# A change to a kernel

A Trainium2 kernel in raw Bass. Each change is traced through the code before it is run; then its result is given, and at the end why.

## The inputs

From the reference program:

~~~python
D_MODEL = 1024
BATCH = 1
SEQ = 512
DEPTH = 1
HEAD_DIM = 128
MIX_WIDTH = D_MODEL
GDN_WIDTH = MIX_WIDTH // 2
RET_WIDTH = MIX_WIDTH - GDN_WIDTH
GDN_HEADS = GDN_WIDTH // HEAD_DIM
RET_HEADS = RET_WIDTH // HEAD_DIM
SHORT_CONV = 4
FFN_CONV = 3
D_FF = ((8 * D_MODEL // 3 + 255) // 256) * 256
CHUNK = 64
RET_ROPE_BASE = 10000.0
EPS = 1e-6
IN_SPLITS = (GDN_WIDTH, GDN_WIDTH, GDN_WIDTH, GDN_WIDTH, GDN_HEADS, GDN_HEADS,
             RET_WIDTH, RET_WIDTH, RET_WIDTH, RET_WIDTH)
IN_COLS = 4 * GDN_WIDTH + 2 * GDN_HEADS + 4 * RET_WIDTH
DEPTH_2 = 2
HEAD_DIM_2 = 64
Q_HEADS = 8
KV_HEADS = 2
GROUP = Q_HEADS // KV_HEADS
ATTN_WIDTH = Q_HEADS * HEAD_DIM_2
KV_WIDTH = KV_HEADS * HEAD_DIM_2
WINDOW = 128
BLOCK = 128
POOL_WIDTH = D_MODEL - ATTN_WIDTH
POOL_WINDOWS = (2, 4, 8, 16)
POOL_GROUPS = len(POOL_WINDOWS)
POOL_GC = POOL_WIDTH // POOL_GROUPS
EVEN_IN = ATTN_WIDTH + 2 * KV_WIDTH + ATTN_WIDTH + POOL_WIDTH + POOL_WIDTH
CONV_WIDTH = D_MODEL
CONV_K = 31
def setup_inputs(seed=0):
    out = dict(first_inputs(seed))
    for name, value in second_inputs(seed + 1).items():
        if name != "x":
            out[name + "_2"] = value
    return out
def setup_inputs(seed=0):
    import zlib
    import numpy as np
    out = dict(_drawn_inputs(seed))
    spreads = {}
    factors = {'gdn_norm_w': 4.504, 'mlp_norm_w': 2.939, 'a_sinks_2': 3.802, 'c_ln_b_2': 4.766}
    for name, (base, spread) in spreads.items():
        noise = np.random.default_rng([zlib.crc32(name.encode()), seed]).standard_normal(out[name].shape)
        drawn = base * np.exp(spread * noise) if base else spread * noise
        out[name] = __import__('jax').numpy.asarray(drawn.astype(out[name].dtype))
    for name, factor in factors.items():
        out[name] = (out[name] * factor).astype(out[name].dtype)
    return out
~~~

## The kernel

This version passes the check below. Parts that the changes do not touch are left out, as marked.

~~~python
import math
from contextlib import ExitStack
import numpy as np
import concourse.bass as bass
from concourse import mybir
P = 128
S = 512
D = 1024
KT = D // P
NB = S // P
H = 4
GW = H * P
IN_COLS = 8 * GW + 2 * H
DFF = 2816
FT = DFF // P
EPS = 1e-6
EVEN_IN = 2304
QH = 8
HD2 = 64
CK = 31
NEG = -1e30
F32 = mybir.dt.float32
F32R = mybir.dt.float32r
ACT = mybir.ActivationFunctionType
ALU = mybir.AluOpType
AX = mybir.AxisListType
MUL, ADD, SUB = ALU.mult, ALU.add, ALU.subtract
VECS = [("attn_norm_w", 8), ("mlp_norm_w", 8), ("final_norm_w", 8), ("pre0", 8), ("pre1", 8),
        ("post0", 8), ("post1", 8), ("pool_scale", 4), ("dw_b", 8), ("ln_g", 8), ("ln_b", 8),
        ("gdn_norm_w", 1)]
VEC_AT, _n = {}, 0
for _name, _rows in VECS:
    VEC_AT[_name] = _n
    _n += _rows
NVEC = _n
U1, U2, U3, U4, U5, U6, U7, U8 = 0, 32, 40, 84, 108, 126, 134, 158
UNITS = 166
# ... lines 38 to 44 stand in the diff
WIDE = (12, U8, U8 + 4)
def unit_half(n):
    for q in QUADS:
        if 0 <= n - 2 * q < 8:
            return q + (n - 2 * q) % 4, (n - 2 * q) // 4
    return n // 2, n % 2
def halves_when_done(u):
    for q in QUADS:
        if 0 <= u - q < 4:
            return 2 * q + 5 + u - q
    for q in WIDE:
        if 0 <= u - q < 4:
            return 2 * q + 8
    return 2 * u + 2
def wide(u):
    return any(0 <= u - q < 4 for q in WIDE)
def split_when_free(p):
    return 4 * p - 2 if 2 * (p - 2) in QUADS else 4 * (p - 1)
def loads_before(p):
    n = 0
    for q in range(p % 2, p + 1, 2):
        n += 3 if U6 <= 2 * q < U7 else 2
# ... lines 67 to 69 left out
def build(nc, a, const, out):
    ctx = ExitStack()
    with ctx:
# ... lines 73 to 81 left out
        AR = 65536
        G = 204800
        IDENT = at("ident", [P, P], F32, G)
        ONES = at("ones", [P, P], F32, G + 512)
# ... lines 86 to 93 left out
        KQ = at("kq", [P, H, 2, S], F32, AR)
# ... lines 95 to 98 left out
        GT = at("gates", [P, 8, S], F32, AR + 32768)
        M = at("m", [P, NB * H, P], F32, AR + 32768)
# ... lines 101 to 108 left out
        RR = at("rr", [P, H, S], F32, AR + 73728)
# ... lines 110 to 145 left out
        ACTS = at("mlp_act", [P, FT, 2, S], F32R, AR + 49152)
# ... lines 147 to 176 left out
        DG = at("tap_diag", [P, sum(PE_TAPS), P], F32, AR + 16384)
# ... lines 178 to 182 left out
        PS = ctx.enter_context(nc.psum_tensor("ps", [P, 8, S], F32))
        MX = PS[:, 4:8, :]
# ... lines 185 to 187 left out
        bank_free = sem("bank_free")
        op_src, op_hi, op_lo = sem("op_src"), sem("op_hi"), sem("op_lo")
        sq_ready, acc_done = sem("sq_ready"), sem("acc_done")
        stat_filled, rstd_ready = sem("stat_filled"), sem("rstd_ready")
        dchain, achain, gchain = sem("dve_step"), sem("act_step"), sem("pool_step")
# ... lines 193 to 206 left out
        g_filled, m_ready, qk_filled = sem("g_filled"), sem("m_ready"), sem("qk_filled")
# ... lines 208 to 214 left out
        rsq_ready, rssq_filled, rr_ready = sem("ret_sq"), sem("ret_ssq_filled"), sem("ret_rstd")
        tok_filled, tokv_ready, tokk_ready = sem("tok_filled"), sem("tok_v_ready"), sem("tok_k_ready")
# ... lines 217 to 219 left out
        so_filled, o_ready, s_ready = sem("so_filled"), sem("gdn_o_ready"), sem("state_ready")
        gate_done = sem("gate_silu")
# ... lines 222 to 227 left out
        ff_prod, ff_hi, ff_lo = sem("ff_product"), sem("ff_hi"), sem("ff_lo")
# ... lines 229 to 245 left out
        def _(sp):
# ... lines 247 to 326 left out
            for p in range(U5 // 2, U6 // 2):
                free_slot(p)
                j = p - U5 // 2
# ... lines 330 to 337 left out
                if j == 0:
                    sp.wait_ge(half_done, 2 * U5)
# ... lines 340 to 346 left out
            for p in range(U6 // 2, U7 // 2):
                free_slot(p)
                c0 = (p - U6 // 2) * 256
# ... lines 350 to 355 left out
            for p in range(U7 // 2, U7 // 2 + 8):
                free_slot(p)
                j = p - U7 // 2
                pair(p, p % 2, w7, (j // 2) * 256 + (j % 2) * D)
                if j == 2:
                    sp.wait_ge(op_src, 40)
                    sp.dma_start(WPOST[:, :], a["post_norm_2"][1:2, :].broadcast_to([P, D])) \
                        .then_inc(wpost_in, 16)
            for p in range(U7 // 2 + 8, U8 // 2):
                free_slot(p)
                pair(p, p % 2, w7, 2 * D + (p - U7 // 2 - 8) * 256)
# ... lines 367 to 377 left out
        def half_k(n):
            u = unit_half(n)[0]
            return 3 if U4 <= u < U5 and ((u - U4) // 2) % 3 == 2 else 4
        def by_heads(n):
            u = unit_half(n)[0]
            return U5 <= u < U5 + 4 or U5 + 6 <= u < U5 + 10
# ... lines 384 to 397 left out
        def _(gp):
# ... lines 399 to 408 left out
            nc.gpsimd.memset(ONES[:, :], 1.0).then_inc(ones_ready, 1)
# ... lines 410 to 425 left out
            gp.wait_ge(m_ready, 1)
# ... lines 427 to 440 left out
            for u in range(U4, UNITS):
                unit(u)
                k = u - U7 - 2
                if 0 <= k < KT:
                    if k == 0:
                        gp.wait_ge(half_done, 2 * U7)
                        gp.wait_ge(par_ready, 4)
                    n0, n1 = sum(PE_TAPS[:k]), sum(PE_TAPS[:k + 1])
# ... lines 449 to 451 left out
                                            .broadcast_to([P, n1 - n0, P]), MUL).then_inc(diag_ready, 1)
        @block.scalar
        def _(act):
            steps = [0]
            def step(ins):
                steps[0] += 1
                ins.then_inc(achain, 1)
                act.wait_ge(achain, steps[0])
            def split_hi(n, i=None):
                p = unit_half(n)[0] // 2
                if n >= UNITS * 2:
                    return
                if i is None:
                    act.wait_ge(raw_in[p % 2], 16 * loads_before(p))
                    if n >= 4:
                        act.wait_ge(half_done, n - 3)
                else:
                    act.wait_ge(raw_in[p % 2], i * 32 + 16 * loads_before(p))
                    act.wait_ge(half_done, i * 8 + n - 3)
                nc.scalar.activation(ring_half(WH, n), raw_half(n), ACT.Copy).then_inc(w_hi, 1)
# ... lines 472 to 480 stand in the diff
                if k >= 2:
                    if st == 6:
                        act.wait_ge(ln_added, k - 1)
                    else:
                        act.wait_ge(acc_done, 8 * acc_round(st) + k - 1)
                nc.scalar.activation(dst, src, ACT.Square).then_inc(sq_ready, 1)
            def stat(st):
                if st == 6:
                    act.wait_ge(ln_added, KT)
                else:
                    act.wait_ge(stat_filled, acc_round(st) + 1)
                step(nc.scalar.activation(RSTD[:, :], PS[:, 6 if st == 6 else 7, :], ACT.Ln,
                                          bias=CB[:, 0:1], scale=1.0 / D))
                nc.scalar.activation(RSTD[:, :], RSTD[:, :], ACT.Exp, scale=-0.5).then_inc(rstd_ready, 1)
            act.wait_ge(par_ready, 1)
            act.wait_ge(ones_ready, 5)
            for k in range(KT):
                act.wait_ge(op_src, k + 1)
                operand_hi(SC[:, k % 2, :], XA[:, k, 0, :], vec("attn_norm_w", k))
                square(0, k, SC[:, k % 2, :], SC[:, 2 + k % 2, :])
                if k % 2 == 1 and k < 7:
                    split_hi(k // 2)
            def tile_silu(u):
                act.wait_ge(conv_ready, u + 1)
                d = KQ[:, u % 4, u // 4, :] if u < 8 else V[:, u - 8, :]
                nc.scalar.activation(d, d, ACT.Silu).then_inc(silu_done, 1)
            def values(c):
                act.wait_ge(tok_filled, 2 * c + 2)
                for h in range(H):
                    nc.scalar.activation(VB[:, h, :], PS[:, 5, h * P:(h + 1) * P], ACT.Copy,
                                         scale=BETA[:, 4 * c + h:4 * c + h + 1]).then_inc(tokv_ready, 1)
# ... lines 512 to 515 left out
            def outputs(c):
                act.wait_ge(so_filled, 2 * c + 1)
                nc.scalar.activation(KQ[:, :, 1, c * P:(c + 1) * P],
                                     PS[:, 6, :].rearrange("p (h i) -> p h i", h=H), ACT.Copy) \
                    .then_inc(o_ready, 1)
# ... lines 521 to 528 left out
            def ret_norm(r):
                act.wait_ge(rssq_filled, r + 1)
                rr = RR[:, 2 * r:2 * r + 2, :]
                step(nc.scalar.activation(rr, MX[:, 0:2, :], ACT.Ln, bias=CB[:, 0:1], scale=1.0 / P))
                nc.scalar.activation(rr, rr, ACT.Exp, scale=-0.5).then_inc(rr_ready, 1)
            for u in range(U1, U2):
# ... lines 535 to 539 left out
                if u == 12:
                    act.wait_ge(silu_done, 8)
                    nc.scalar.activation(SQ4[:, :, :], KQ[:, :, 0, :], ACT.Square).then_inc(sqk, 1)
# ... lines 543 to 550 left out
                    nc.scalar.activation(SQ4[:, :, :], KQ[:, :, 1, :], ACT.Square).then_inc(sqk, 1)
# ... lines 552 to 557 left out
                if u == 14:
# ... lines 559 to 566 left out
                    nc.scalar.activation(M[:, :, :], M[:, :, :], ACT.Exp, scale=-1.0).then_inc(dexp, 1)
# ... lines 568 to 575 left out
                if u == 25:
                    act.wait_ge(ro_ready, 4)
                    nc.scalar.activation(RR[:, :, :], RV[:, :, :, :].rearrange("p h b i -> p h (b i)"),
                                         ACT.Square).then_inc(rsq_ready, 1)
                    ret_norm(0)
                if u == 26:
                    new_values(0)
                    values(1)
                    outputs(0)
                if u == 27:
                    weights_t(1)
                    ret_norm(1)
                if u == 28:
                    new_values(1)
                    values(2)
                    outputs(1)
                if u == 29:
                    act.wait_ge(bank_free, M1 + 28)
                    nc.scalar.activation(GT[:, 0:4, :], GT[:, 0:4, :], ACT.Silu).then_inc(gate_done, 1)
                    weights_t(2)
                if u == 30:
                    new_values(2)
                    values(3)
                    outputs(2)
                if u == 31:
# ... lines 601 to 618 stand in the diff
            def from_residual(k):
                act.wait_ge(bank_free, M2 + k + 1)
                operand_hi(RES[:, k, :], XB[:, k, 0, :], vec("mlp_norm_w", k))
                square(1, k, RES[:, k, :], SQ2[:, k % 2, :])
            for u in range(U2, U3):
                k = u - U2
                splits(u)
                act.wait_ge(xt_filled, 8 + k + 1)
                if k >= 2:
                    act.wait_ge(bank_free, M2 + k - 1)
                nc.scalar.activation(XT2[:, k % 2, :], PS[:, 4 + k % 4, :], ACT.Copy).then_inc(xt_taken, 1)
                if k >= 1:
                    from_residual(k - 1)
            from_residual(KT - 1)
            stat(1)
            with act.Fori(0, 11) as i:
                for j in range(4):
                    split_hi(2 * (U3 + j) + 3, i)
                    split_hi(2 * (U3 + j) + 4, i)
                    if j < 2:
                        act.wait_ge(ff_conv, i * 2 + j + 1)
                        nc.scalar.activation(CF[:, j, :], CF[:, j, :], ACT.Silu).then_inc(ff_silu, 1)
                    else:
                        act.wait_ge(ff_prod, i * 2 + j - 1)
                        nc.scalar.activation(ACTS[:, bass.ds(i * 2 + (j - 2), 1), 0, :]
                                             .rearrange("p a s -> p (a s)"), PRODF[:, j - 2, :], ACT.Copy) \
                            .then_inc(ff_hi, 1)
            for u in range(U4, U5 + 1):
                if u > U4 and (u - U4) % 6 == 0:
                    for k in (2 * ((u - U4) // 6) - 2, 2 * ((u - U4) // 6) - 1):
                        act.wait_ge(bank_free, M4 + k + 1)
# ... lines 650 to 658 stand in the diff
            def probs(j):
                act.wait_ge(sc_ready, j + 1)
                lo = P if j < 2 else 0
                for t in range(4):
                    nc.scalar.activation(SB[:, j % 2, t, lo:256], SB[:, j % 2, t, lo:256], ACT.Exp,
                                         bias=AS[:, 1, t:t + 1], accum_out=AS[:, 2, t:t + 1]) \
                        .then_inc(p_exp, 1)
                nc.scalar.activation(AS[:, 3, 0:4], AS[:, 3, 0:4], ACT.Exp).then_inc(p_exp, 1)
            for u in range(U5, U6):
                splits(u)
                if u == U5:
                    stat(3)
                j = u - (U5 + 6)
                if j == 0:
                    act.wait_ge(vt_filled, 1)
                    nc.scalar.activation(VS[:, :, :], PS[:, 7, :].rearrange("p (b d) -> p b d", b=NB),
                                         ACT.Copy).then_inc(vt_ready, 1)
                if 1 <= j <= 8:
                    act.wait_ge(pt_filled, j)
                    lo = 1 if j - 1 < 2 else 0
# ... lines 679 to 681 left out
                if 0 <= j < 8:
                    probs(j)
                if 1 <= j <= 8:
                    b, kv = (j - 1) // 2, (j - 1) % 2
                    act.wait_ge(ov_filled, j)
                    nc.scalar.activation(MIXF[kv * HD2:(kv + 1) * HD2, 0:4, b * P:(b + 1) * P],
                                         PS[kv * HD2:(kv + 1) * HD2, 6, :]
                                         .rearrange("p (t i) -> p t i", t=4), ACT.Copy).then_inc(ov_taken, 1)
                if j == 9:
                    act.wait_ge(py_filled, 1)
                    for g in range(4):
                        nc.scalar.activation(PL[:, g, :], MX[:, g, :], ACT.Copy,
                                             scale=vec("pool_scale", g)).then_inc(py_taken, 1)
                    act.wait_ge(bank_free, M5 + 10)
                    nc.scalar.activation(GA[:, :, :], GA[:, :, :], ACT.Silu).then_inc(gate_done, 1)
                if j == 10:
                    for t in range(4):
                        act.wait_ge(op_src, 24 + t + 1)
                        operand_hi(MIXF[:, t, :], XB[:, t, 0, :], 1.0)
                if j >= 9:
# ... lines 702 to 724 stand in the diff
            stat(5)
            for u in range(U7, U8):
                splits(u)
                j = u - U7
                if j < 16 and j % 4 >= 2:
                    act.wait_ge(bank_free, M7 + j + 1)
                    nc.scalar.activation(ABUF[:, j % 4, :], ABUF[:, j % 4, :], ACT.Sigmoid) \
                        .then_inc(sig_done, 1)
            split_hi(2 * U8 + 3)
            for k in range(KT):
                act.wait_ge(bank_free, M7 + 16 + k + 1)
                nc.scalar.activation(GT3[:, k, :], GT3[:, k, :], ACT.Silu).then_inc(gate_done, 1)
            for k in range(KT):
                act.wait_ge(cm_taken, k + 1)
                square(6, k, CV[:, k, :], CT[:, k % 2, :])
            stat(6)
            for k in range(KT + 1):
                if k < KT:
                    act.wait_ge(ln_in, k + 1)
                    nc.scalar.activation(CV[:, k, :], CV[:, k, :], ACT.Silu, bias=vec("ln_b", k)) \
                        .then_inc(ln_done, 1)
                if k >= 1:
                    act.wait_ge(op_src, 40 + k)
                    operand_hi(CV[:, k - 1, :], XB[:, k - 1, 0, :], 1.0)
                if k >= 2:
                    split_hi(2 * U8 + k + 2)
# ... lines 751 to 755 left out
            def squares_by_token(g):
                for b in range(NB):
# ... lines 758 to 763 left out
                    nc.scalar.activation(CT[:, b % 2, :], PS[:, (M8 + b) % 4, :], ACT.Square,
# ... lines 765 to 767 left out
            split_hi(2 * U8 + 11)
            squares_by_token(0)
            for k in range(4):
                split_hi(2 * U8 + 12 + k)
# ... lines 772 to 777 left out
        def _(dve):
# ... lines 779 to 799 left out
            MX16 = MX.rearrange("p b (h i) -> p (b h) i", h=H)
# ... lines 801 to 810 left out
            for k in range(KT + 1):
                if k < KT:
# ... lines 813 to 815 left out
                    v.tensor_copy(SC[:, k % 2, :], PS[:, 4 + k % 4, :]).then_inc(op_src, 1)
                if k >= 1:
                    q = k - 1
                    dve.wait_ge(op_src, q + 1)
                    operand_lo(q, SC[:, q % 2, :], XA[:, q, 1, :], XA[:, q, 0, :], vec("attn_norm_w", q))
                    accumulate(0, q, SC[:, 2 + q % 2, :])
            def conv_tile(u):
                t = {0: 4, 1: 0, 2: 8}[u // 4] + u % 4
                d = KQ[:, u % 4, u // 4, :] if u < 8 else V[:, u - 8, :]
                x = PAD[:, u % 2, :]
                v.tensor_tensor(x[:, 3:3 + S], PS[:, u % 4, :], RSTD[:, :], MUL).then_inc(bank_free, 1)
                dve.wait_ge(bank_free, u + 1)
# ... lines 828 to 834 left out
            def rotate_tile(u):
# ... lines 836 to 840 left out
                v.stream_shuffle(SC[:, u % 2, :], PS[:, u % 4, :], SWAP).then_inc(bank_free, 1)
                dve.wait_ge(bank_free, u + 1)
# ... lines 843 to 869 left out
            def keys(c):
# ... lines 871 to 876 left out
                v.tensor_tensor(KD[:, :, :], kt, KDC[:, 4 * c:4 * c + 4].unsqueeze(2)
                                .broadcast_to([P, H, P]), MUL).then_inc(tokk_ready, 1)
                if c > 0:
                    v.tensor_tensor(QD[:, :, :], KQ[:, :, 1, c * P:(c + 1) * P],
# ... lines 881 to 892 left out
            for u in range(U1, U2):
# ... lines 894 to 907 left out
                if u == 12:
# ... lines 909 to 914 left out
                                                op0=MUL, op1=MUL))
                    step(v.tensor_scalar(SPB, SPB, 1.0, None, ADD))
                    v.reciprocal(BETA, SPB).then_inc(gb_ready, 1)
                    v.tensor_tensor(T[:, :, :], UPPER.unsqueeze(1).broadcast_to([P, 16, P]), lastdim(GG), MUL) \
                        .then_inc(gu_ready, 1)
                    dve.wait_ge(r4_ready, 1)
                    v.tensor_tensor(KQ[:, :, 0, :], KQ[:, :, 0, :], R4[:, :, :], MUL).then_inc(kq_normed, 1)
                if u == 13:
                    dve.wait_ge(gc_filled, 1)
                    v.tensor_copy(GC, PS[:, 4, 0:16]).then_inc(gc_ready, 1)
                    dve.wait_ge(r4_ready, 2)
                    v.tensor_tensor(KQ[:, :, 1, :], KQ[:, :, 1, :], R4[:, :, :], MUL).then_inc(kq_normed, 1)
                if u == 14:
                    dve.wait_ge(eb_ready, 1)
                    step(v.scalar_tensor_tensor(out=BEN, in0=BETA, scalar=-1.0, in1=EGC, op0=MUL, op1=MUL))
                    dve.wait_ge(eb_ready, 2)
                    v.tensor_tensor(TT[:, :, :], MX16, lastdim(GC), SUB).then_inc(x1_ready, 1)
                    dve.wait_ge(x1_ready, 1)
                    v.tensor_scalar(T[:, :, :], TT[:, :, :], 0.0, None, ALU.min).then_inc(dmm_ready, 1)
                    v.tensor_scalar(M[:, :, :], TT[:, :, :], 0.0, None, ALU.max).then_inc(dmm_ready, 1)
# ... lines 935 to 943 stand in the diff
                    dve.wait_ge(qk_filled, 1)
                    v.tensor_tensor(QKT[:, :, :], MX16, T[:, :, :], MUL).then_inc(qkt_ready, 1)
                    dve.wait_ge(qkt_ready, 1)
                    dve.wait_ge(m_ready, 1)
                    step(v.tensor_tensor(T[:, :, :], M[:, :, :], PAIRM.unsqueeze(1).broadcast_to([P, 16, P]), MUL))
                    v.scalar_tensor_tensor(out=T[:, :, :], in0=T[:, :, :], scalar=-1.0,
                                           in1=IDENT[:, :].unsqueeze(1).broadcast_to([P, 16, P]),
                                           op0=MUL, op1=ADD).then_inc(t2_ready, 1)
                if 18 <= u <= 23:
                    level(u - 18)
                if u in RET_GAP:
                    ret_scores(RET_GAP.index(u))
                if u in (24, 26, 28, 30):
                    keys((u - 24) // 2)
                if not 12 <= u < 15:
                    tile_done(u)
                if u == 0:
                    dve.wait_ge(rstd_ready, 1)
                if u < 12:
                    conv_tile(u)
                elif u < 15:
                    pass
                elif u == 15:
                    dve.wait_ge(rcol_ready, 1)
# ... lines 968 to 973 stand in the diff
                    v.tensor_tensor(GT[:, u - 24, :], PS[:, u % 4, :], RSTD[:, :], MUL).then_inc(bank_free, 1)
                if u == 1:
                    dve.wait_ge(c2_in, 96)
                    v.tensor_copy(ABH[:, :, :], ABR[:, :, :]).then_inc(ab_split, 1)
                    dve.wait_ge(ab_split, 1)
                    v.tensor_tensor(ABL[:, :, :], ABR[:, :, :], f32(ABH[:, :, :]), SUB).then_inc(ab_split, 1)
                    v.tensor_tensor(CS[:, 0, :], CS[:, 0, :], RSTD[:, :], MUL)
                    step(v.tensor_tensor(CS[:, 1, :], CS[:, 1, :], RSTD[:, :], MUL))
                if u == 30:
                    dve.wait_ge(rr_ready, 2)
                    for h in range(H):
                        o = RV[:, h, :, :].rearrange("p b i -> p (b i)")
                        step(v.tensor_tensor(o, o, RR[:, h, :], MUL))
                        if h == 0:
                            dve.wait_ge(gate_done, 1)
                        v.tensor_tensor(o, o, GT[:, h, :], MUL).then_inc(op_src, 1)
            for h in range(H):
                operand_lo(8 + h, RV[:, h, :, :].rearrange("p b i -> p (b i)"), XA[:, h, 1, :], XA[:, h, 0, :])
            dve.wait_ge(rr_ready, 3)
            for h in range(H + 1):
                if h < H:
                    o = KQ[:, h, 1, :]
                    step(v.scalar_tensor_tensor(out=o, in0=o, scalar=vec("gdn_norm_w"), in1=RR[:, h, :],
                                                op0=MUL, op1=MUL))
                    if h == 0:
                        dve.wait_ge(gate_done, 2)
                    v.tensor_tensor(o, o, GT[:, 4 + h, :], MUL).then_inc(op_src, 1)
                if h >= 1:
                    operand_lo(12 + h - 1, KQ[:, h - 1, 1, :], XA[:, 3 + h, 1, :], XA[:, 3 + h, 0, :])
# ... lines 1003 to 1005 left out
            for k in range(KT):
                tile_done(U2 + k)
                dve.wait_ge(xt_taken, k + 1)
                v.tensor_tensor(RES[:, k, :], PS[:, (M2 + k) % 4, :], XT2[:, k % 2, :], ADD) \
                    .then_inc(bank_free, 1)
                if k >= 1:
                    after_residual(k - 1)
            dve.wait_ge(bank_free, M2 + KT)
# ... lines 1014 to 1019 left out
            with dve.Fori(0, 11) as i:
                late[0] = i * PER
                for j in range(4):
# ... lines 1023 to 1025 left out
                    t = i * 2 + (j % 2 + FT * (j // 2))
                    w = [MCW[:, q, bass.ds(t, 1)] for q in range(3)]
                    v.tensor_tensor(x[:, 3:3 + S], PS[:, j, :], RSTD[:, :], MUL).then_inc(bank_free, 1)
                    dve.wait_ge(bank_free, i * 4 + (M3 + j + 1))
# ... lines 1030 to 1040 left out
                for j in range(2):
                    dve.wait_ge(ff_hi, i * 2 + (j + 1))
                    act_hi, act_lo = (ACTS[:, bass.ds(i * 2 + j, 1), q, :].rearrange("p a s -> p (a s)")
                                      for q in range(2))
                    v.tensor_tensor(act_lo, PRODF[:, j, :], f32(act_hi), SUB).then_inc(ff_lo, 1)
# ... lines 1046 to 1048 left out
            for k in range(KT):
                tile_done(U4 + 6 * (k // 2) + 4 + k % 2)
                v.tensor_tensor(RES[:, k, :], PS[:, (M4 + k) % 4, :], RES[:, k, :], ADD).then_inc(bank_free, 1)
# ... lines 1052 to 1055 left out
            for k in range(KT + 1):
                if k < KT:
                    v.scalar_tensor_tensor(out=RES[:, k, :], in0=RES[:, k, :], scalar=vec("final_norm_w", k),
                                           in1=RSTD[:, :], op0=MUL, op1=MUL).then_inc(op_src, 1)
                if k >= 1:
                    dve.wait_ge(op_src, 16 + k)
# ... lines 1062 to 1095 left out
            for u in range(U5, U6):
                n = u - U5
# ... lines 1098 to 1106 left out
                v.tensor_tensor(dst, bank, RSTD[:, :], MUL).then_inc(bank_free, 1)
                if 10 <= n < 14:
                    dve.wait_ge(bank_free, M5 + n + 1)
                    pool(n - 10)
                if n == 16:
                    dve.wait_ge(ov_taken, 8)
                    dve.wait_ge(gate_done, 3)
                    for t in range(4):
                        v.tensor_tensor(MIXF[:, t, :], MIXF[:, t, :], GA[:, t, :], MUL).then_inc(op_src, 1)
# ... lines 1116 to 1118 left out
            for g in range(5):
                if g < 4:
                    dve.wait_ge(gate_done, 4 + g)
                    v.tensor_tensor(MIXF[:, 4 + g, :], PL[:, g, :], GB[:, g, :], MUL).then_inc(op_src, 1)
                if g >= 1:
                    operand_lo(36 + g - 1, MIXF[:, 3 + g, :], XB[:, 3 + g, 1, :], XB[:, 3 + g, 0, :])
            def post(st, name, f, yt):
                dve.wait_ge(rstd_ready, st + 1)
                for k in range(KT + 1):
                    if k < KT:
                        step(v.scalar_tensor_tensor(out=yt[:, k % 2, :], in0=Y[:, k, :], scalar=vec(name, k),
                                                    in1=RSTD[:, :], op0=MUL, op1=MUL))
                        v.tensor_tensor(RES[:, k, :], RES[:, k, :], yt[:, k % 2, :], ADD).then_inc(op_src, 1)
                    if k >= 1:
                        q = k - 1
                        dve.wait_ge(op_src, 32 + k)
                        operand_lo(f + q, RES[:, q, :], XA[:, q, 1, :], XA[:, q, 0, :], vec("pre1", q))
                        accumulate(5, q, SQ3[:, q % 2, :])
            for k in range(KT):
                tile_done(U6 + k)
                v.tensor_copy(Y[:, k, :], PS[:, (M6 + k) % 4, :]).then_inc(bank_free, 1)
# ... lines 1140 to 1145 left out
            todo = [(k, i) for k in range(KT) for i in range(CK - PE_TAPS[k] + 1)]
            def taps(n, tiles):
                for _ in range(n):
# ... lines 1149 to 1156 left out
                    elif i < CK - PE_TAPS[k]:
# ... lines 1158 to 1163 left out
            for u in range(U7, U8):
                n = u - U7
# ... lines 1166 to 1170 left out
                if n < 16 and n % 4 >= 2:
                    v.tensor_tensor(dst, bank, RSTD[:, :], MUL).then_inc(bank_free, 1)
                    dve.wait_ge(bank_free, M7 + n + 1)
# ... lines 1174 to 1177 left out
                else:
                    v.tensor_tensor(dst, bank, RSTD[:, :], MUL).then_inc(bank_free, 1)
# ... lines 1180 to 1190 left out
            dve.wait_ge(gate_done, 16 - 1)
            for k in range(KT + 2):
# ... lines 1193 to 1195 left out
                if 1 <= k <= KT:
                    dve.wait_ge(ln_done, k)
                    v.tensor_tensor(CV[:, k - 1, :], CV[:, k - 1, :], GT3[:, k - 1, :], MUL) \
                        .then_inc(op_src, 1)
# ... lines 1200 to 1202 left out
            for g in range(2):
                for b in range(NB):
                    dve.wait_ge(ysq_done, 4 * g + b + 1)
                    v.tensor_tensor(YTOK[:, b, g * 512:(g + 1) * 512], PS[:, (M8 + b) % 4, :],
                                    WPOST[:, g * 512:(g + 1) * 512], MUL).then_inc(bank_free, 1)
# ... lines 1208 to 1211 left out
            dve.wait_ge(bank_free, M8 + 8)
# ... lines 1213 to 1216 left out
                    v.scalar_tensor_tensor(out=y, in0=y, scalar=AS[:, 3, b:b + 1],
                                           in1=REST[:, b, g * 512:(g + 1) * 512],
                                           op0=MUL, op1=ADD).then_inc(ot_ready, 1)
        @block.tensor
        def _(pe):
            mm, tr = nc.tensor.matmul, nc.tensor.transpose
            def operand(f):
                pe.wait_ge(op_hi, f + 1)
                pe.wait_ge(op_lo, f + 1)
            def three(out, w_hi_, w_lo_, x_hi_, x_lo_, first, last):
                mm(out, w_hi_, x_hi_, start=first, stop=False)
                mm(out, w_hi_, x_lo_, start=False, stop=False)
                return mm(out, w_lo_, x_hi_, start=False, stop=last)
            def half_unit(n, out, X, k0, kn, first, last, fill=None, later=None):
                for s_ in (w_hi, w_lo):
                    pe.wait_ge(s_, n + 1 if later is None else later + (n + 1))
                for k in range(kn):
                    if fill is not None:
                        operand(8 * fill + k0 + k)
                    ins = three(out, WH[:, n % 4, k, :], WL[:, n % 4, k, :],
# ... lines 1237 to 1242 stand in the diff
                        if u == q:
                            for j in range(4):
# ... lines 1245 to 1250 stand in the diff
                                  fill if u == q else None)
                        return
                if m >= 4:
                    pe.wait_ge(bank_free, m - 3 if mlater is None else mlater + (m - 3))
                out = PS[:, m % 4, :]
                half_unit(2 * u, out, X, 0, 4, True, False, fill, later)
                half_unit(2 * u + 1, out, X, 4, 4, False, True, fill, later)
            def wide_half(n, X, fill=None, last_of=None):
                q0 = max(q for q in WIDE if q <= n // 2)
                k = n - 2 * q0
                m = q0 if q0 < U2 else M8 + q0 - U8
                for s_ in (w_hi, w_lo):
                    pe.wait_ge(s_, n + 1)
                if fill is not None:
                    operand(8 * fill + k)
                w, wl = (r[:, n % 4, :, :].rearrange("p t c -> p (t c)") for r in (WH, WL))
                for b in range(NB):
                    if k == 0:
                        pe.wait_ge(bank_free, m + b - 3)
                    xh, xl = (X[:, k, q, b * P:(b + 1) * P] for q in range(2))
# ... lines 1271 to 1274 left out
            def stat(st):
                pe.wait_ge(acc_done, 8 * (acc_round(st) + 1))
                mm(PS[:, 7, :], ONES[:, :], ACC[:, :], start=True, stop=True).then_inc(stat_filled, 1)
            def rstd_columns(n):
                pe.wait_ge(rstd_ready, n)
                for b in range(NB):
                    ins = mm(PS[:, 6, b:b + 1], RSTD[0:1, b * P:(b + 1) * P], ONES[0:1, 0:1],
# ... lines 1282 to 1293 left out
            for k in range(KT):
                if k >= 4:
                    pe.wait_ge(op_src, k - 3)
# ... lines 1297 to 1300 left out
            def ret_head(h):
# ... lines 1302 to 1307 left out
                def score(jb):
                    if 4 * h + jb >= 2:
                        pe.wait_ge(rs_ready, 4 * h + jb - 1)
                    mm(PS[:, 4 + jb % 2, 0:S - jb * P], RK[:, h % 2, jb * P:(jb + 1) * P],
                       RQ[:, h % 2, jb * P:], start=True, stop=True).then_inc(rs_filled, 1)
                def value(jb):
                    pe.wait_ge(rs_ready, 4 * h + jb + 1)
                    ins = mm(PS[:, 6, jb * P:], RV[:, h, jb, :], RS[:, jb % 2, 0:S - jb * P],
# ... lines 1316 to 1323 left out
            def level(l):
# ... lines 1325 to 1327 left out
                for c in range(NB):
# ... lines 1329 to 1333 left out
                    for h in range(H):
                        a_ = 4 * c + h
                        ins = mm(PS[:, 4 + c, h * 64:(h + 1) * 64], M[:, a_, :], half(TT[:, a_, :], 1),
                                 start=True, stop=True)
                    ins.then_inc(xp_filled, 1)
                for c in range(NB):
                    pe.wait_ge(xs_ready, 4 * l + c + 1)
                    pe.wait_ge(xz_ready, 4 * l + c + 1)
                    for h in range(H):
                        a_ = 4 * c + h
                        ins = mm(PS[:, 4 + c, 256 + h * 64:256 + (h + 1) * 64], T[:, a_, :],
                                 half(XZ[:, c, h, :], 1), start=True, stop=True)
                        if l < 5:
                            ins = mm(PS[:, 4 + c, h * 64:(h + 1) * 64], XZ[:, c, h, :],
                                     half(T[:, a_, :], 0), start=True, stop=True)
                    ins.then_inc(txp_filled, 1)
            def by_token(c):
                if c >= 1:
                    pe.wait_ge(tokk_ready, c)
                    pe.wait_ge(tokv_ready, 4 * c)
                for j, bank in ((0, 4), (1, 5)):
                    for h in range(H):
                        src = KQ[:, h, 0, c * P:(c + 1) * P] if j == 0 else V[:, h, c * P:(c + 1) * P]
                        ins = tr(PS[:, bank, h * P:(h + 1) * P], src, IDENT[:, :])
                    ins.then_inc(tok_filled, 1)
            def weights_t(c):
                pe.wait_ge(tokk_ready, c + 1)
                pe.wait_ge(o_ready, c)
                for h in range(H):
                    ins = mm(PS[:, 6, h * P:(h + 1) * P], KB[:, h, :], TT[:, 4 * c + h, :], start=True, stop=True)
                ins.then_inc(nw_filled, 1)
            def new_values(c):
                pe.wait_ge(tokv_ready, 4 * (c + 1))
# ... lines 1367 to 1369 left out
                for h in range(H):
                    o = PS[:, 7, h * P:(h + 1) * P]
                    ins = mm(o, TT[:, 4 * c + h, :], VB[:, h, :], start=True, stop=(c == 0))
                    if c >= 1:
                        ins = mm(o, NW[:, h, :], ST8[:, h, :], start=False, stop=True)
                ins.then_inc(u_filled, 1)
            def out_and_state(c):
# ... lines 1377 to 1382 left out
                for h in range(H):
                    o = PS[:, 6, h * P:(h + 1) * P]
                    ins = mm(o, UU[:, h, :], QKT[:, 4 * c + h, :], start=True, stop=(c == 0))
                    if c >= 1:
                        ins = mm(o, ST8[:, h, :], QD[:, h, :], start=False, stop=True)
                ins.then_inc(so_filled, 1)
                if c < NB - 1:
                    if c == 0:
                        pe.wait_ge(tokk_ready, 1)
                    for h in range(H):
                        ins = mm(PS[:, 7, h * P:(h + 1) * P], KD[:, h, :], UU[:, h, :], start=True, stop=True)
                    ins.then_inc(so_filled, 1)
            def ret_ssq(r):
                pe.wait_ge(rsq_ready, 1)
                pe.wait_ge(tokk_ready, r + 1)
                pe.wait_ge(tokv_ready, 4 * (r + 1))
                for h in range(2):
                    ins = mm(PS[:, 4 + h, :], ONES[:, :], RR[:, 2 * r + h, :], start=True, stop=True)
                ins.then_inc(rssq_filled, 1)
            for u in range(U1, U2):
# ... lines 1403 to 1422 left out
                if u == 12 or u == 13:
# ... lines 1424 to 1426 left out
                    if u == 13:
                        pe.wait_ge(r4_ready, 1)
                        pe.wait_ge(gu_ready, 1)
                        mm(PS[:, 4, 0:16], UPPER, GG, start=True, stop=True).then_inc(gc_filled, 1)
                    for h in (1, 2, 3, 0):
                        if h == 0 and u == 13:
                            pe.wait_ge(gc_ready, 1)
                        ins = mm(PS[:, 4 + h, :], ONES[:, :], SQ4[:, h, :], start=True, stop=True)
                    ins.then_inc(ssq_filled, 1)
                if u == 14:
                    pe.wait_ge(r4_ready, 2)
                    for c in range(NB):
                        ins = mm(PS[:, 4 + c, :], ONES[:, :],
                                 T[:, 4 * c:4 * c + 4, :].rearrange("p h i -> p (h i)"), start=True, stop=True)
                    ins.then_inc(gcb_filled, 1)
                if u == 15 or u == 16:
# ... lines 1443 to 1445 left out
                    else:
                        pe.wait_ge(m_ready, 1)
                    for c in range(NB):
                        for h in range(H):
                            ins = mm(PS[:, 4 + c, h * P:(h + 1) * P], KQ[:, h, 0, c * P:(c + 1) * P],
                                     KQ[:, h, u - 15, c * P:(c + 1) * P], start=True, stop=True)
                    ins.then_inc(g_filled if u == 15 else qk_filled, 1)
# ... lines 1453 to 1472 left out
                if u == 26:
                    new_values(0)
                    pe.wait_ge(rr_ready, 1)
                    by_token(1)
                    out_and_state(0)
                if u == 27:
                    weights_t(1)
                    ret_ssq(1)
                if u == 28:
                    new_values(1)
                    pe.wait_ge(rr_ready, 2)
                    by_token(2)
                    out_and_state(1)
                if u == 29:
                    weights_t(2)
                if u == 30:
                    new_values(2)
                    by_token(3)
                    out_and_state(2)
                if u == 31:
# ... lines 1493 to 1505 stand in the diff
                    pe.wait_ge(x2_in, 16 * NB)
                    pe.wait_ge(rr_ready, 3)
                if k >= 4:
                    pe.wait_ge(xt_taken, k - 3)
                for b in range(NB):
                    ins = tr(PS[:, 4 + k % 4, b * P:(b + 1) * P], XTOK2[:, b, k * P:(k + 1) * P], IDENT[:, :])
                ins.then_inc(xt_filled, 1)
            pe.wait_ge(xt_taken, KT)
            stat(1)
            operand(23)
# ... lines 1516 to 1529 stand in the diff
                                  g == 0 and hf == 0, g == 2 and hf == 1, later=i * 24)
            stat(2)
            def probs_t(j):
                pe.wait_ge(p_ready, j + 1)
                if j >= 1:
                    pe.wait_ge(ov_taken, j)
                else:
                    pe.wait_ge(vt_ready, 1)
                for t in range(4):
                    for w in range(1 if j < 2 else 0, 2):
                        ins = tr(PS[:, 6 + t // 2, (2 * (t % 2) + w) * P:(2 * (t % 2) + w + 1) * P],
                                 SB[:, j % 2, t, w * P:(w + 1) * P], IDENT[:, :])
                ins.then_inc(pt_filled, 1)
            def scores(j):
                b, kv = j // 2, j % 2
                r = slice(kv * HD2, (kv + 1) * HD2)
                if j >= 1:
                    pe.wait_ge(sc_ready, j)
                for t in range(4):
                    lo = 0 if b else P
                    ins = mm(PS[:, 4 + t // 2, (t % 2) * 256 + lo:(t % 2 + 1) * 256],
# ... lines 1551 to 1553 left out
            def values(j):
# ... lines 1555 to 1557 left out
                for w in range(0 if b else 1, 2):
                    ins = mm(PS[r, 6, :], VS[:, b - 1 + w, r], PTS[:, :, w, :],
                             start=(w == (0 if b else 1)), stop=(w == 1))
                ins.then_inc(ov_filled, 1)
            for u in range(U5, U6):
                n = u - U5
                unit(u, M5 + n, XA, fill=3 if n == 0 else None, midway=3)
                j = n - 6
                if j == 0:
                    pe.wait_ge(bank_free, M5 + 6)
# ... lines 1568 to 1577 left out
                if j == 9:
# ... lines 1579 to 1581 left out
                    for g in range(4):
                        ins = mm(PS[:, 4 + g, :], PW[:, g, :], PL[:, g, :], start=True, stop=True)
                    ins.then_inc(py_filled, 1)
            for k in range(KT):
                unit(U6 + k, M6 + k, XB, fill=4 if k == 0 else None)
            pe.wait_ge(py_taken, 4)
            stat(4)
            def conv_part(k):
# ... lines 1590 to 1595 left out
                n = PE_TAPS[k]
                for t in range(n):
                    i = CK - n + t
                    ins = mm(PS[:, 4 + k % 3, :], DG[:, sum(PE_TAPS[:k]) + t, :], GLU[:, k, i:i + S],
# ... lines 1600 to 1603 left out
            for n in range(24):
                unit(U7 + n, M7 + n, XA, fill=5 if n == 0 else None, midway=5)
# ... lines 1606 to 1608 left out
            for k in range(KT):
                pe.wait_ge(cv_ready, k + 1)
                ins = mm(PS[:, 7, :], ONES[:, :], CV[:, k, :], start=(k == 0), stop=(k == KT - 1))
            ins.then_inc(cm_filled, 1)
            for k in range(KT):
                pe.wait_ge(sq_ready, 48 + k + 1)
                ins = mm(PS[:, 6, :], ONES[:, :], CT[:, k % 2, :], start=(k == 0), stop=(k == KT - 1))
# ... lines 1616 to 1681 left out
~~~

## The check

Each version is built for the chip and then run in the instruction-level simulator with its race detector on. The run must end, and the outputs must be finite and agree with the reference within bounds. A version can fail by a data race, a semaphore race, a deadlock, NaN or inf, wrong values, a read of memory that it has not written, or a refusal by the build. The simulator fills memory that was never written with NaN and refuses most reads of bytes that still belong to an earlier tile.

## Change 1, to the kernel above

~~~diff
--- before.py
+++ after.py
@@ -38,7 +38,7 @@
 M1, M2, M3, M4, M5, M6, M7, M8 = 0, 32, 40, 84, 92, 110, 118, 142
 PAIRS = UNITS // 2
 FILL = {1: 0, 2: 1, 3: 2, 5: 3, 6: 4, 7: 5, 8: 6}
-PE_TAPS = [6, 6, 6, 6, 6, 6, 8, 8]
+PE_TAPS = [6, 6, 7, 7, 7, 7, 8, 8]
 REST_BANK = [4, 5, 7, 6]
 RET_GAP = [19, 20, 23, 24]
 QUADS = (U2, U5, U6, U7)
@@ -472,9 +472,8 @@
             def splits(u):
                 if u not in QUADS:
                     split_hi(2 * u + 3)
-                split_hi(2 * u + 4)
-            def split_early(u):
-                split_hi(2 * u + 3)
+                if u not in QUADS and u + 1 not in QUADS:
+                    split_hi(2 * u + 4)
             def operand_hi(src, dst, scale):
                 nc.scalar.activation(dst, src, ACT.Copy, scale=scale).then_inc(op_hi, 1)
             def square(st, k, src, dst):
@@ -601,18 +600,20 @@
                     weights_t(3)
                     new_values(3)
                     outputs(3)
+                    act.wait_ge(o_ready, 4)
+                    nc.scalar.activation(RR[:, :, :], KQ[:, :, 1, :], ACT.Square).then_inc(rsq_ready, 1)
+                    act.wait_ge(bank_free, M1 + 32)
+                    nc.scalar.activation(GT[:, 4:8, :], GT[:, 4:8, :], ACT.Silu).then_inc(gate_done, 1)
             act.wait_ge(half_done, 2 * U2)
-            split_early(U2)
             for h in range(H):
                 act.wait_ge(op_src, 8 + h + 1)
                 operand_hi(RV[:, h, :, :].rearrange("p b i -> p (b i)"), XA[:, h, 0, :], 1.0)
-            act.wait_ge(o_ready, 4)
-            nc.scalar.activation(RR[:, :, :], KQ[:, :, 1, :], ACT.Square).then_inc(rsq_ready, 1)
+            split_hi(2 * U2 + 2)
+            split_hi(2 * U2 + 3)
             act.wait_ge(rssq_filled, 3)
             step(nc.scalar.activation(RR[:, :, :], MX, ACT.Ln, bias=CB[:, 0:1], scale=1.0 / P))
             nc.scalar.activation(RR[:, :, :], RR[:, :, :], ACT.Exp, scale=-0.5).then_inc(rr_ready, 1)
-            act.wait_ge(bank_free, M1 + 32)
-            nc.scalar.activation(GT[:, 4:8, :], GT[:, 4:8, :], ACT.Silu).then_inc(gate_done, 1)
+            split_hi(2 * U2 + 4)
             for h in range(H):
                 act.wait_ge(op_src, 12 + h + 1)
                 operand_hi(KQ[:, h, 1, :], XA[:, 4 + h, 0, :], 1.0)
@@ -650,9 +651,13 @@
                         square(2, k, RES[:, k, :], SQ4B[:, k % 2, :])
                 if u < U5:
                     splits(u)
-            split_early(U5)
             stat(2)
+            split_hi(2 * U5 + 2)
             for k in range(KT):
+                if k == 4:
+                    split_hi(2 * U5 + 3)
+                if k == 7:
+                    split_hi(2 * U5 + 4)
                 act.wait_ge(op_src, 16 + k + 1)
                 operand_hi(RES[:, k, :], XA[:, k, 0, :], vec("pre0", k))
                 square(3, k, RES[:, k, :], SQ3[:, k % 2, :])
@@ -702,23 +707,29 @@
                     g = j - 9
                     act.wait_ge(bank_free, M5 + 14 + g + 1)
                     nc.scalar.activation(GB[:, g, :], GB[:, g, :], ACT.Silu).then_inc(gate_done, 1)
-            split_early(U6)
+            split_hi(2 * U6 + 2)
+            split_hi(2 * U6 + 3)
             act.wait_ge(bank_free, M5 + 18)
             nc.scalar.activation(GB[:, 3, :], GB[:, 3, :], ACT.Silu).then_inc(gate_done, 1)
             for g in range(4):
                 act.wait_ge(op_src, 28 + g + 1)
                 operand_hi(MIXF[:, 4 + g, :], XB[:, 4 + g, 0, :], 1.0)
+            split_hi(2 * U6 + 4)
             for u in range(U6, U7):
                 splits(u)
                 k = u - U6
                 if k >= 1:
                     act.wait_ge(bank_free, M6 + k)
                     square(4, k - 1, Y[:, k - 1, :], SQ3[:, (k - 1) % 2, :])
-            split_early(U7)
             act.wait_ge(bank_free, M6 + KT)
             square(4, KT - 1, Y[:, KT - 1, :], SQ3[:, 1, :])
             stat(4)
+            split_hi(2 * U7 + 2)
             for k in range(KT):
+                if k == 4:
+                    split_hi(2 * U7 + 3)
+                if k == 7:
+                    split_hi(2 * U7 + 4)
                 act.wait_ge(op_src, 32 + k + 1)
                 operand_hi(RES[:, k, :], XA[:, k, 0, :], vec("pre1", k))
                 square(5, k, RES[:, k, :], SQ3[:, k % 2, :])
@@ -935,9 +946,6 @@
                     dve.wait_ge(lb_ready, 1)
                     dve.wait_ge(dexp, 2)
                     step(v.tensor_tensor(M[:, :, :], M[:, :, :], LB[:, :, :], MUL))
-                if u == 15:
-                    dve.wait_ge(g_filled, 1)
-                    v.tensor_tensor(M[:, :, :], MX16, M[:, :, :], MUL).then_inc(m_ready, 1)
                 if u == 16:
                     dve.wait_ge(dt_ready, 1)
                     v.tensor_copy(KDC.unsqueeze(2), T[:, :, P - 1:P])
@@ -968,6 +976,8 @@
                     for b in range(NB):
                         v.tensor_scalar(RV[:, :, b, :], PS[:, b, :].rearrange("p (h d) -> p h d", h=H),
                                         RCOL[:, b:b + 1], None, MUL).then_inc(bank_free, 1)
+                    dve.wait_ge(g_filled, 1)
+                    v.tensor_tensor(M[:, :, :], MX16, M[:, :, :], MUL).then_inc(m_ready, 1)
                 elif u < 24:
                     rotate_tile(u)
                 else:
@@ -1237,6 +1247,14 @@
                                 X[:, k0 + k, 0, :], X[:, k0 + k, 1, :],
                                 first and k == 0, last and k == kn - 1)
                 ins.then_inc(half_done, 1)
+            def deltanet_ssq():
+                pe.wait_ge(rsq_ready, 2)
+                pe.wait_ge(tokk_ready, 4)
+                pe.wait_ge(tokv_ready, 16)
+                pe.wait_ge(o_ready, 4)
+                for h in range(H):
+                    ins = mm(PS[:, 4 + h, :], ONES[:, :], RR[:, h, :], start=True, stop=True)
+                ins.then_inc(rssq_filled, 1)
             def unit(u, m, X, fill=None, later=None, mlater=None, midway=None):
                 for q in QUADS:
                     if 0 <= u - q < 4:
@@ -1245,6 +1263,8 @@
                                 pe.wait_ge(bank_free, m + j - 3)
                                 half_unit(2 * q + j, PS[:, (m + j) % 4, :], X, 0, 4, True, False,
                                           fill if j == 0 else None)
+                                if j == 1 and u == U2:
+                                    deltanet_ssq()
                             if midway is not None:
                                 stat(midway)
                         half_unit(2 * q + 4 + u - q, PS[:, m % 4, :], X, 4, 4, False, True,
@@ -1493,13 +1513,6 @@
                     weights_t(3)
                     new_values(3)
                     out_and_state(3)
-            pe.wait_ge(rsq_ready, 2)
-            pe.wait_ge(tokk_ready, 4)
-            pe.wait_ge(tokv_ready, 16)
-            pe.wait_ge(o_ready, 4)
-            for h in range(H):
-                ins = mm(PS[:, 4 + h, :], ONES[:, :], RR[:, h, :], start=True, stop=True)
-            ins.then_inc(rssq_filled, 1)
             for k in range(KT):
                 unit(U2 + k, M2 + k, XA, fill=1 if k == 0 else None)
                 if k == 0:
@@ -1516,14 +1529,17 @@
             with pe.Fori(0, 11) as i:
                 for j in range(4):
                     unit(U3 + j, M3 + j, XB, later=i * 8, mlater=i * 4)
-            pe.wait_ge(ff_hi, FT)
-            pe.wait_ge(ff_lo, FT)
+            pe.wait_ge(ff_hi, 16)
+            pe.wait_ge(ff_lo, 16)
             with pe.Fori(0, 2) as i:
                 for j in range(12):
                     g, t, o = j // 2 % 3, j % 2, j // 6
                     m = M4 + 2 * o + t
                     if g == 0:
                         pe.wait_ge(bank_free, i * 4 + (m - 3))
+                    if g == 2:
+                        pe.wait_ge(ff_hi, FT)
+                        pe.wait_ge(ff_lo, FT)
                     kn = 4 if g < 2 else 3
                     for hf in range(2):
                         half_unit(2 * (U4 + j) + hf, PS[:, m % 4, :], ACTS, 8 * g + kn * hf, kn,
~~~

### Trace

1. The diff, in order.
- `PE_TAPS` rises from sum 52 to 58: `DG`, `DVE` tap list, PE convolution taps.
- `splits` drops some `split_hi` calls and `split_early` goes: `WH` ring, `w_hi`.
- ACT, u = 31: the square of `KQ[:, :, 1, :]` into `RR` and the Silu of `GT[:, 4:8]` move up; splits 66, 67, 68 are placed after. `RR`, `rsq_ready`, `gate_done`.
- ACT at U5, U6, U7: the three deferred splits of each quad are placed by hand.
- DVE: `M = MX16 * M` moves behind the `RV` copies of u = 15. `M`, banks 4–7, `m_ready`.
- PE: `deltanet_ssq` moves between the second and third half of the U2 quad. Banks 4–7, `rssq_filled`.
- PE, U4: the wait for all of `ACTS` becomes 16 first and 22 at g = 2.

2. Taps. `DG` starts at AR + 16384 and held 52 * 512 = 26624 bytes; it now holds 29696, ending at AR + 46080 instead of AR + 43008. The neighbours in use at that time are left out. The DVE list `CK - PE_TAPS[k] + 1` sums to 198 instead of 204, and PE starts at `i = CK - n + t`, so taps 0..CK-n-1 and CK-n..30 still partition the 31. Both sides use the same list. The body of `taps` is left out; nothing printed contradicts the new counts.

3. Does the split order stay 0, 1, 2, ...? QUADS are 32, 108, 126, 134. `splits(31)` issues 65 only; 66 and 67 follow the RV operands, 68 follows the Exp; `splits(32)` issues nothing; `splits(33)` starts at 69. For U5: `splits(107)` issues 217, then 218, 219 (k = 4), 220 (k = 7), and `splits(109)` starts at 221. For U6: 253, then 254, 255, 256, then 257. For U7: 269, then 270, 271, 272, then 273. No number is lost or doubled, so `w_hi` keeps its meaning.

4. Can a deferred split deadlock? Each waits `half_done` n - 3. Split 220 waits 217, meaning half 216 is done. Half 216 needs splits up to 216 and operands 24..27, that is k = 0..3, which ACT issued before its k = 7. The DVE low parts need only those. Split 272 waits 269: half 268 needs operands 40..43, again k = 0..3. Split 256 waits 253: half 252 needs operands 32..35, issued at j = 10. Split 68 waits 65: half 64 needs operands 8..11, issued just above it. These close.

5. The U2 quad. PE runs halves 64 and 65, then `deltanet_ssq`, then 66 and 67. ACT reaches `rssq_filled` 3 only after splits 66 and 67; half 65 needs split 65, from `splits(31)`. `deltanet_ssq` waits `rsq_ready` 2, which ACT now gives in u = 31. It writes banks 4–7 while the quad uses 0–3, and the bank waits (`tokk_ready` 4, `tokv_ready` 16, `o_ready` 4) travel with it. The transposes into bank 4 still wait `rr_ready` 3. No cycle and no bank conflict here.

6. ACT, u = 31, `bank_free` 32. The DVE gives it in its own u = 31, after its u = 30 block, which waits `rr_ready` 2 and `gate_done` 1. ACT gives those at u = 27 and u = 29. Half 63 needs split 64 from `splits(30)`. No cycle.

7. Who still reads `RR` when the moved square writes it? The DVE at u = 30 does, for h = 0..3, `step(v.tensor_tensor(o, o, RR[:, h, :], MUL))`, then the gate multiply with `.then_inc(op_src, 1)`, reaching `op_src` 12. Before the change, ACT ran `act.wait_ge(op_src, 8 + h + 1)` up to 12 and only then wrote `RR`, so all four reads had finished. Now the write is preceded only by `act.wait_ge(o_ready, 4)`, which ACT itself increments in `outputs(3)`. The `bank_free` 32 wait, which would imply the DVE's u = 30 block, comes after the square.

8. Is there another path from the DVE's `RR` reads to that square? ACT's `outputs(3)` waits `so_filled` 7, from PE `out_and_state(3)`. On PE that follows `weights_t(3)` (waits `tokk_ready` 4 and `o_ready` 3) and `new_values(3)` (waits `tokv_ready` 16). `tokk_ready` 4 comes from `keys(3)`, which the DVE runs at u = 30 before `tile_done(30)` and before the `RR` block. PE's unit 31 waits `bank_free` 28, from DVE u = 27. None of the printed waits reaches past the `RR` reads.

9. The one open link is the state update that gives `ST8` for chunk 3. If a DVE instruction at u = 31 made it, `new_values(3)` would wait for it and order the reads. Its lines are left out. The printed DVE loop has no call between `keys` and `tile_done`, nor after the u = 30 block. `KD` is a single buffer that PE reads in `out_and_state(c - 1)`, so `keys(c)` must already follow that read, which is also the earliest point for the state of c - 1. That suggests, without proving, that the update belongs to `keys(3)`, ahead of the `RR` reads. The Trainium skill's overview says that engines run in parallel and synchronize only through semaphores, so the write and the reads are then unordered.

10. `M` moved. `g_filled` is given by PE at u = 15, and PE at u = 16 waits `m_ready` before rewriting banks 4–7. The DVE now reaches the multiply after `tile_done(15)`, which is halves 24..31, all due before PE's u = 16. The earlier `step(M * LB)` stands before it. The Pool engine also waits `m_ready`; whether its low splits of halves up to 31 stand before that wait is left out. If they stood after it, a cycle would form.

11. U4 waits. g = 0 and g = 1 read `ACTS` tiles 0..15, covered by 16; g = 2 reads 16..21, covered by `FT` = 22. ACT and DVE increment `ff_hi` and `ff_lo` in tile order, and nothing in their loops waits for U4 halves. Writes to tiles 16..21 touch other bytes. This closes.

12. Weighing. Split order, quads, U4 waits and `deltanet_ssq` hold. The fault met first is the early square into `RR`: it overtakes the `op_src` 12 wait that kept it behind the DVE's reads, and no printed wait replaces it. A hidden state update at u = 31 could still order it. The cycle through `m_ready` is only possible. The forecast is a data race on `RR`.

Verdict before the run: it fails with a data race (chance of passing: 33 in 100).

### Result

The version failed with a data race.

~~~text
RaceCondition: Single-core race (core 0)
WRITE(rr_78) without proper synchronization with prior op READ(rr_78) which is DVE instruction #267, but this WRITE is only synchronized with DVE instructions through #265.
Prior Instruction I-2996 : DVE TensorTensor wait:S[ret_rstd]>=2 out=[dt.float32@ret_v_66_set:[[2048, 128], [1, 512]]] in=[dt.float32@ret_v_66_set:[[2048, 128], [1, 512]], dt.float32@rr_78_set:[[2048, 128], [1, 512]]] op=AluOpType.mult  update:S[dve_step]++1
Current Instruction I-1412 : ACT Activation wait:S[gdn_o_ready]>=4 out=[dt.float32@rr_78_set:[[2048, 128], [1, 2048]]] in=[dt.float32@kq_63_set+512:[[4096, 128], [1024, 4], [1, 512]], 0, 1, 0] func=ActivationFunctionType.Square  update:S[ret_sq]++1
~~~

## Trying a fix

Step 7 found this: the `ACT` Square waiting `gdn_o_ready` >= 4 overwrites `rr_78` while DVE #267, the multiply waiting `ret_rstd` >= 2, may still read it; ACT is synchronized only through #265. The repair restores the lost wait for `op_src` 12 before the square, keeping its earlier place.

~~~diff
--- before.py
+++ after.py
@@ -602,4 +602,5 @@
                     outputs(3)
                     act.wait_ge(o_ready, 4)
+                    act.wait_ge(op_src, 8 + H)
                     nc.scalar.activation(RR[:, :, :], KQ[:, :, 1, :], ACT.Square).then_inc(rsq_ready, 1)
                     act.wait_ge(bank_free, M1 + 32)
~~~

`op_src` reaches 12 only after the DVE's fourth gate multiply, and every `RR` read is stepped before its multiply. The DVE block at u = 30 needs `rr_ready` 2 and `gate_done` 1, which ACT gives at u = 27 and u = 29, so no cycle forms. Increment 13 needs `rr_ready` 3, after this wait. The remaining risk is a hidden fault in the left-out layout around `DG` or in the later split placement; most printed orders close. Chance of passing: 82 in 100.

The patched version passed the check.

The run confirms that the wait for `op_src` 12 closes the race on `RR`, and that no count or deadlock fault lay behind it; the patched version was not run on a chip. The patch cures the fault. It gives up only the overlap of the Square with the DVE's `RR` block at u = 30: the moved Silu already waited `bank_free` 32, which the DVE gives after that block.

## Why change 1 failed

The deciding rule is from the Trainium skill's overview: engines run in parallel and are ordered only through semaphores. ACT itself increments `o_ready`, so waiting for it adds no order with the DVE beyond what ACT already had through `so_filled`; the message puts that at #265, before the read #267. Before the change, the loop of `act.wait_ge(op_src, 8 + h + 1)` protected them. A chip has the same unordered write and read, so the factors that `ret_norm` left in `RR` could be overwritten before use; that was not run on a chip.

The trace in hindsight. The forecast was right. Step 7 decided it, and step 8 holds: no other printed wait orders the reads. Steps 1 and 2 miscount the taps: the new `PE_TAPS` sums to 56, not 58, so `DG` holds 28672 bytes and ends at AR + 45056, and the DVE list sums to 200, not 198. Step 6 misnumbers a split: half 63 needs split 63, not 64, and `splits(30)` issues both. None of these slips touches the fault. Step 9 rested on left-out lines, the place of the chunk 3 state update, and only leaned to a race; the message settles it. Step 2 rested on the unseen neighbours of `DG` and the unseen body of `taps`. Step 10 left a possible cycle through `m_ready` open; the patched version keeps those lines and ran to its end, so neither that cycle nor a `DG` overlap fails the check.

To carry over. When an overwrite of a shared buffer is moved earlier past waits on one engine, find which of those waits kept the write behind the other engine's last reads, and check that a wait still before the write implies them; a semaphore the writing engine increments itself may not.
